# A change to a kernel

A Trainium2 kernel in raw Bass. Each change is traced through the code before it is run; then its result is given, and at the end why.

## The inputs

From the reference program:

~~~python
D_MODEL = 1024
BATCH = 1
SEQ = 256
DEPTH = 2
N_MEM = 256
XA_HEADS = 4
XA_HD = D_MODEL // XA_HEADS
W_A = D_MODEL
H_A = 8
HD_A = W_A // H_A
CONV_A = 4
C_RG = 8.0
W_B = D_MODEL // 2
POOL_WINDOWS = (2, 4, 8, 16)
G_B = len(POOL_WINDOWS)
HD_B = W_B // G_B
IN_AB = 2 * W_A + W_B
OUT_AB = W_A + W_B
CONV_C = 31
D_FF = 3 * D_MODEL
CONV_F = 3
EPS = 1e-6
N_EVEN = (DEPTH + 1) // 2
N_ODD = DEPTH // 2
DEPTH_2 = 1
HEAD_DIM = 64
BLOCK = 128
DIL_PATTERNS = ((128, 1), (512, 4), (2048, 16))
N_DIL_GROUPS = 3
DIL_HEADS_PER_GROUP = 8
DIL_HEADS = N_DIL_GROUPS * DIL_HEADS_PER_GROUP
DIL_WIDTH = DIL_HEADS * HEAD_DIM
DIL_MERGED = DIL_HEADS_PER_GROUP * HEAD_DIM
SWA_WINDOW = 128
SWA_Q_HEADS = 16
SWA_KV_HEADS = 2
SWA_Q_WIDTH = SWA_Q_HEADS * HEAD_DIM
SWA_KV_WIDTH = SWA_KV_HEADS * HEAD_DIM
IN_WIDTHS = (DIL_WIDTH, DIL_WIDTH, DIL_WIDTH, SWA_Q_WIDTH, SWA_KV_WIDTH, SWA_KV_WIDTH, D_MODEL, D_MODEL)
IN_WIDTH = sum(IN_WIDTHS)
MOE_GROUPS = 4
EXPERTS_PER_GROUP = 8
def setup_inputs(seed=0):
    out = dict(first_inputs(seed))
    for name, value in second_inputs(seed + 1).items():
        if name != "x":
            out[name + "_2"] = value
    return out
def setup_inputs(seed=0):
    import zlib
    import numpy as np
    out = dict(_drawn_inputs(seed))
    spreads = {}
    factors = {'a_gate_x_b': 8.0,
     'a_gate_a_b': 8.0,
     'c_norm': 8.501,
     'c_b_pw1': 14.597,
     'c_ln_b': 7.907,
     'c_b_pw2': 2.7,
     'xa_norm': 8.0,
     'xa_mem_norm': 6.512,
     'f_dw_b': 8.106,
     'b_group_2': 8.0,
     'b_router_2': 2.939,
     'c_dw_b': 8.0,
     'c_ln_g': 3.129}
    for name, (base, spread) in spreads.items():
        noise = np.random.default_rng([zlib.crc32(name.encode()), seed]).standard_normal(out[name].shape)
        drawn = base * np.exp(spread * noise) if base else spread * noise
        out[name] = __import__('jax').numpy.asarray(drawn.astype(out[name].dtype))
    for name, factor in factors.items():
        out[name] = (out[name] * factor).astype(out[name].dtype)
    return out
~~~

## The kernel

This version passes the check below. Parts that the changes do not touch are left out, as marked.

~~~python
from contextlib import ExitStack, contextmanager
import numpy as np
import concourse.bass as bass
from concourse import mybir
F32 = mybir.dt.float32
F32R = mybir.dt.float32r
ACT = mybir.ActivationFunctionType
ALU = mybir.AluOpType
AX = mybir.AxisListType
P = 128
T = 256
TT = T // P
D = 1024
KC = D // P
SLAB = 1024
# ... lines 16 to 24 left out
CONV_A, CONV_C, CONV_F = 4, 31, 3
CONV_TAPS = 8
OFF_PE = 2
CW = 4 * (KC - OFF_PE) // 2
XH = 4
POOLS = (2, 4, 8, 16)
RAW = 12
HALF = RAW // 2
RING = 32
SPLIT = 4
# ... lines 35 to 40 left out
S0, _n = {}, 0
for _name, _k in PHASES:
    S0[_name] = _n
# ... lines 44 to 56 left out
USES, USE0 = [], {}
def _uses(name, who):
    USE0[name] = len(USES)
# ... lines 60 to 102 left out
NORMS = {n: i for i, n in enumerate(
    ["ab", "mem", "xa0", "f0", "c", "ln", "xa1", "f1", "final", "mix", "moe", "out"])}
def spread_no(name):
    return NORMS[name] + (name != "out")
PAIRS = {n: i for i, n in enumerate(["q0", "f0", "pw1", "q1", "f1", "win", "moe"])}
ACCS = {n: i for i, n in enumerate(["about", "wo0", "f0", "pw2", "wo1", "f1", "brd", "brs", "wout", "moe"])}
KB = 1024
MAP = [("raw", 48), ("wh", 16), ("wl", 16), ("x", 8), ("ah", 8), ("al", 8), ("mh", 8), ("ml", 8),
       ("yh", 12), ("yl", 12), ("arena", 46), ("konst", 6.5), ("cols", 3.25), ("tmp", 7), ("memr", 1)]
# ... lines 112 to 120 left out
def gate_slab(n):
    return S0["gk"] + 3 * n
def k0_slab(j):
    return S0["gk"] + 3 * (j // 2) + 1 + j % 2
TAP_AT = [6, 8, 9, 11, 13, 15, 16, 18]
SHORT0, SHORT1 = -(-S0["win"] // RAW) * RAW, S0["moe"] // RAW * RAW
def slot_of(s):
    return s % (HALF if SHORT0 <= s < SHORT1 else RAW)
def fills_of(s):
    if s < SHORT0:
        return s // RAW + 1
    if s < SHORT1:
        return SHORT0 // RAW + (s - SHORT0) // HALF + 1
    return s // RAW + 1 + ((SHORT1 - SHORT0) // HALF - (SHORT1 - SHORT0) // RAW if s % RAW < HALF
                           else -((SHORT1 - SHORT0) // RAW))
def back_to_same(s):
    if SHORT0 + HALF <= s < SHORT1 + HALF:
# ... lines 138 to 146 stand in the diff
    def __init__(self, base, step=0, i=None):
        self.base, self.step, self.i = base, step, i
    def __add__(self, k):
        return At(self.base + k, self.step, self.i)
    def of(self, f):
        a = f(self.base)
        if self.i is None:
            return a
        return self.i * (f(self.base + self.step) - a) + a
class Program:
    def __init__(self, eng, chain):
        self.eng, self.chain, self.count, self.last, self.before = eng, chain, {}, None, []
    def done(self, ins, sem=None):
        sem = self.chain if sem is None else sem
        if self.last is not None:
            self.before = self.before[-1:] + [(self.last, self.count[self.last.name])]
        ins.then_inc(sem, 1)
        base, k = self.count.get(sem.name, (None, 0))
        self.count[sem.name] = (base, k + 1)
        self.last = sem
# ... lines 167 to 173 left out
        before = {s.name: self.count.get(s.name, (None, 0))[1] for s in raised}
# ... lines 175 to 183 left out
        self.last = last
def program(nc, stream, cols_in, konst_in, masks_in, x_in, mem_in, router_in, out):
    ctx = ExitStack()
    with ctx:
# ... lines 188 to 191 left out
        def S(name):
            if name not in sems:
                sems[name] = ctx.enter_context(nc.semaphore(name))
            return sems[name]
        raw = sb("raw", "raw", 0, [P, RAW, SLAB])
# ... lines 197 to 204 left out
        yh = sb("yh", "yh", 0, [P, 12, T], F32R)
        yl = sb("yl", "yl", 0, [P, 12, T], F32R)
        mem = sb("mem_t", "arena", 16, [P, KC, T])
# ... lines 208 to 217 left out
        xr = sb("xr", "arena", 0, [P, KC, T])
# ... lines 219 to 254 left out
        idle = max(HALF, S0["moe"] - SHORT1)
        ring = [raw[:, n, :] for n in range(idle, RAW)] + [ring_m[:, n, :] for n in range(4)] + \
            [raw[:, n, :] for n in range(idle)] + [ring_y[:, n, :] for n in range(6)] + \
# ... lines 258 to 282 left out
        pw = [ctx.enter_context(nc.psum_tensor(f"pw{n}", [P, 512], F32)) for n in range(4)]
        acc = [ctx.enter_context(nc.psum_tensor(f"acc{n}", [P, 512], F32)) for n in range(4)]
        def acc_of(n):
            return acc[n // 2][:, (n % 2) * T:(n % 2) * T + T]
# ... lines 287 to 290 left out
        raw_in = [S(f"raw_in{n}") for n in range(RAW)]
        moe_in = [S(f"moe_in{n}") for n in range(RING // 2)]
        w_hi, w_lo_v, w_lo_p = S("w_hi"), S("w_lo_vector"), S("w_lo_pool")
        slab_done, mm_done = S("slab_done"), S("products_done")
        empty_v, empty_a = S("bank_emptied_vector"), S("bank_emptied_scalar")
        acc_full, acc_out = S("sum_full"), S("sum_taken")
        sq_ready, stat_full, ms_ready = S("squares"), S("sums_full"), S("mean_square")
        rstd_ready, diag_ready, bc_full = S("rstd_column"), S("diagonal"), S("spread_full")
        rstd_b_ready = S("rstd_spread")
        pair_hi, pair_lo = S("a_hi"), S("a_lo")
# ... lines 301 to 307 stand in the diff
        def wait_raw(eng, s):
            eng.wait_ge(raw_in[slot_of(s.base)], s.of(lambda n: 16 * fills_of(n)))
        def wait_expert(eng, s):
            m = s + -S0["moe"]
            eng.wait_ge(moe_in[m.base % RING // 2], m.of(lambda n: 32 * (n // RING + 1)))
        def wait_slab(eng, s):
            eng.wait_ge(slab_done, s.of(lambda n: n + 1))
        def wait_emptied(eng, u):
            eng.wait_ge(empty_v if USES[u] == "v" else empty_a, emptied(u))
        def wait_acc(eng, phase, n):
            n |= 1
            if n < KC - 1:
                eng.wait_ge(acc_full, (KC - 1) * ACCS[phase] + n + 1)
# ... lines 321 to 328 left out
        def conv_acc(c):
            return (acc[1], acc[2], acc[3], pw[(USE0["v1"] + 3) % 4])[c % 4]
        def expert_at(n):
            return n % 2, n // 2
        def gu_slab(p):
            return S0["moe"] + (24 * p - 8 if p else 0)
# ... lines 335 to 360 left out
        def _(sp):
            def load(s, d=None):
                b, d = s.base, d or s
                if b >= RAW:
                    was = s + -back_to_same(b)
                    if was.base < S0["moe"] and not unsplit(was.base):
                        wait_split(sp, was)
                    else:
                        wait_slab(sp, was)
                if b == SHORT1 + HALF:
                    sp.wait_ge(S("attn2_hi"), NH)
                src = stream[d.base] if d.i is None else \
                    stream[bass.ds(d.i * d.step + d.base, 1), :, :].rearrange("a p n -> (a p) n")
# ... lines 374 to 386 stand in the diff
                    load(At(late * RAW + j, RAW, i))
            for s in range(SHORT0, SHORT0 + RAW):
                load(At(s))
            with sp.Fori(0, (SHORT1 - SHORT0) // RAW - 1) as i:
                for j in range(RAW):
                    load(At(SHORT0 + RAW + j, RAW, i))
            for s in range(SHORT1, S0["moe"]):
                load(At(s))
            def inputs_at(p):
                return [S0["moe"] + EXPERT * (2 * p + e) + k for e, k in map(expert_at, range(16))]
            def outputs_at(p):
                return [S0["moe"] + EXPERT * (2 * p + e) + 8 + k for e, k in map(expert_at, range(8))]
            def load_expert(m, d):
                n = m.base % RING
                if m.base >= RING:
                    wait_slab(sp, m + (S0["moe"] - RING))
                elif n == 0:
                    sp.wait_ge(S("attn2_hi"), NH)
                elif n == RAW - idle:
                    sp.wait_ge(S("mixed_lo"), KC)
                elif RAW - idle + 4 <= n < RAW + 4:
                    wait_split(sp, At(max(s for s in range(S0["moe"]) if slot_of(s) == n - (RAW - idle) - 4)))
                elif n == RAW + 4:
                    wait_slab(sp, At(S0["moe"] - 1))
                elif n == RING - 2:
                    sp.wait_ge(S("h_turned"), 4)
                src = stream[d.base] if d.i is None else \
                    stream[bass.ds(d.i * d.step + d.base, 1), :, :].rearrange("a p n -> (a p) n")
                sp.dma_start(ring[n], src).then_inc(moe_in[n // 2], 16)
# ... lines 416 to 426 left out
            with sp.If(over > 0):
                wait_slab(sp, At(NSLAB - 1))
                with sp.Fori(0, NE) as i:
                    sp.wait_ge(S("dense_down"), i + 1)
                    for j in range(EXPERT):
                        sp.dma_start(raw[:, j, :], stream[bass.ds(i * EXPERT + (S0["moe"] + j), 1), :, :]
# ... lines 433 to 437 left out
        def _(act):
            A = Program(act, S("scalar_chain"))
            def split(s):
                if s.base >= S0["moe"] or unsplit(s.base):
                    return
# ... lines 443 to 448 stand in the diff
            def squares(src, ready, gain=None, name=None):
                for c in range(KC):
                    ready(c)
                    A.done(act.activation(sq[:, c, :], src[:, c, :], ACT.Square), sq_ready)
                    if gain is not None:
                        A.done(act.activation(ah[:, c, :], src[:, c, :], ACT.Copy, scale=col(gain, c)), pair_hi)
# ... lines 455 to 459 left out
            for c in range(0, KC, 2):
                act.wait_ge(x_landed[c // 4], 16)
                A.done(act.activation(ax[:, c, :], x[:, c, :], ACT.Copy, scale=col("ab_norm", c)), S("x_gained_scalar"))
            act.dma_start(inv[:], konst_in[:, P:P + 4 * T].rearrange("p (g t) -> p g t", g=4)) \
                .then_inc(S("mem_in"), 16)
            act.dma_start(mem[:], mem_in).then_inc(S("mem_in"), 16)
# ... lines 466 to 468 left out
            squares(mem, lambda c: None)
# ... lines 470 to 472 left out
            def mem_hi(l, c):
                act.wait_ge(S("mem_normed"), KC * l + c + 1)
                src = mem1 if l else mem
                A.done(act.activation(mh[:, c, :], src[:, c, :], ACT.Copy, scale=col(f"mem_norm{l}", c)), S("m_hi"))
            def gelu(h):
                wait_emptied(act, USE0["abin"] + 12 + h)
                A.done(act.activation(z[:, h, :], z[:, h, :], ACT.Gelu_apprx_tanh), S("gate_gelu"))
            for n in range(20):
# ... lines 481 to 483 left out
                    act.wait_ge(stat_full, 2)
                if n + 1 in TAP_AT:
                    h = TAP_AT.index(n + 1)
# ... lines 487 to 503 stand in the diff
            for n in range(4):
                split(At(gate_slab(n) + AHEAD))
                if n == 0:
                    gelu(6)
                    gelu(7)
                for h in (2 * n, 2 * n + 1):
                    u = USE0["gk"] + 5 * n + h % 2
# ... lines 511 to 516 left out
                                          scale=0.5), empty_a)
                    A.fence()
                    A.done(act.activation(a_t[:, h, :], t[2 + h % 2][:], ACT.Exp, bias=n4sp[:, h:h + 1],
                                          scale=n4sp[:, h:h + 1]))
# ... lines 521 to 536 stand in the diff
            def row_splits(phase):
                for n in range(dict(PHASES)[phase]):
                    split(At(S0[phase] + n + AHEAD))
            def cross(l):
                name, n_u = f"x{l}", USE0[f"x{l}"]
                for h in range(XH + 1):
# ... lines 543 to 548 left out
                    if h >= 1:
                        for qt in range(TT):
                            k = x_turn(h - 1) + qt
                            act.wait_ge(mm_done, MM0[name] + k + 1)
                            A.done(act.activation(pt[:, (h - 1) % 2, :, qt * P:qt * P + P],
                                                  pw[(n_u + k) % 4][:, 0:T].rearrange("p (a q) -> p a q", a=TT),
                                                  ACT.Copy), empty_a)
                        k = x_turn(h - 1) + 2
                        act.wait_ge(mm_done, MM0[name] + k + 1)
                        A.done(act.activation(yh[:, 2 * h - 2:2 * h, :],
                                              pw[(n_u + k) % 4][:, :].rearrange("p (a q) -> p a q", a=2),
                                              ACT.Copy), S("cross_hi"))
            def glu(name, J):
                base = S0[name]
                def step(j, i=None):
# ... lines 564 to 573 left out
                    A.done(act.activation(yh[:, j % 4, :], hid[:, j % 2, :], ACT.Copy), S("ffn_hid_hi"))
# ... lines 575 to 587 left out
            squares(x, lambda c: wait_new_x(act, "about", c), "xa_norm0")
# ... lines 589 to 598 left out
            def glu_tanh(c):
                wait_emptied(act, USE0["pw1"] + 2 * c + 1)
                tb = t[2 * (c % 2) + 1][:]
                A.done(act.activation(tb, tb, ACT.Tanh, bias=hbc[:, c:c + 1], scale=0.5), S("glu_tanh"))
            def off_taps(lo, hi):
                for m in range(lo, hi):
                    c, k = m % OFF_PE, m // OFF_PE
                    w, src = col("c_dw_w", c * CONV_C + k), hpad[:, c, k:k + T]
# ... lines 607 to 621 left out
            for c in range(OFF_PE, KC):
                wait_slab(act, At(S0["cw"] + 4 * (c // 2 - OFF_PE // 2) + 3))
# ... lines 624 to 718 left out
            act.wait_ge(rstd_ready, NORMS["moe"] + 1)
# ... lines 720 to 743 left out
            def turned_out(p):
                act.wait_ge(S("hidden_turned"), (p + 1).of(lambda n: n))
                A.done(act.activation(ht[:], pw[2][:, :].rearrange("p (n s) -> p n s", n=4), ACT.Copy),
                       S("hidden_turned_out"))
            def back_out(p):
                act.wait_ge(S("slots_turned"), (p + 1).of(lambda n: n))
                A.done(act.activation(back[:, p.base % 2, :], pw[3][:, 0:T], ACT.Copy), S("slots_turned_out"))
# ... lines 751 to 777 left out
            with act.If(over > 0):
                with act.Fori(0, NE) as i:
# ... lines 780 to 784 left out
                    for n in range(2):
                        act.activation(dense_turned[:, 2 * n:2 * n + 2, :],
                                       pw[n][:, :].rearrange("p (c t) -> p c t", c=2), ACT.Copy) \
                            .then_inc(S("dense_turned"), 1)
            squares(x, lambda c: wait_new_x(act, "moe", c))
        @block.gpsimd
# ... lines 791 to 797 stand in the diff
                                          wh[:, s.base % SPLIT, :].bitcast(F32), ALU.subtract), w_lo_p)
            def splits(s, n):
                for k in range(n):
                    split(At(s + k + AHEAD))
            def rstd(name):
                pool.wait_ge(ms_ready, NORMS[name] + 1)
                G.fence()
                G.done(pool.tensor_tensor(rcol, ms, mhalf, ALU.pow), rstd_ready)
# ... lines 806 to 808 left out
            for n in range(20):
                if n + AHEAD >= 20:
                    split(At(S0["abin"] + n + AHEAD))
                if n == 4:
                    rstd("mem")
                if n in (7, 10, 13, 16):
                    g = (n - 7) // 3
                    wait_emptied(pool, USE0["abin"] + g)
                    src = z[:, 16 + g, :]
                    for j in range(g + 1):
                        d, dst = 1 << j, t[2 + j % 2][:]
                        G.fence()
                        G.done(pool.tensor_copy(dst[:, 0:d], src[:, 0:d]))
                        G.done(pool.tensor_tensor(dst[:, d:T], src[:, d:T], src[:, 0:T - d], ALU.add))
                        src = dst
                    G.fence()
# ... lines 825 to 835 stand in the diff
            rstd("xa0")
            for n in range(KC):
                split(At(S0["q0"] + n + AHEAD))
                if n == 3:
                    pool.wait_ge(S("mem_again"), 16)
                    pool.wait_ge(rstd_b_ready, NORMS["mem"] + 1)
                for c in range(2 * n - 6, 2 * n - 4) if 3 <= n < 7 else ():
                    G.done(pool.tensor_tensor(mem1[:, c, :], mem1[:, c, :], mem_rstd[:], ALU.mult),
# ... lines 844 to 846 left out
            def glu(name, J):
                base = S0[name]
                def step(j, i=None):
# ... lines 850 to 857 left out
                    G.done(pool.tensor_tensor(yl[:, j % 4, :], hid[:, j % 2, :], yh[:, j % 4, :].bitcast(F32),
                                              ALU.subtract), S("ffn_hid_lo"))
# ... lines 860 to 862 left out
                with G.loop(trips, {w_lo_p: 6, S("ffn_hid_lo"): 4}, S("ffn_hid_lo")) as i:
# ... lines 864 to 870 left out
            def off_taps(lo, hi):
                for m in range(max(lo, OFF_PE), hi):
                    c = m % OFF_PE
                    pool.wait_ge(S("tap_product"), m + 1)
                    G.fence(OFF_PE - 1)
                    G.done(pool.tensor_tensor(cv[:, c, :], cv[:, c, :], tap[:, m % 4, :], ALU.add), S("tap_added"))
# ... lines 877 to 893 left out
            rstd("moe")
            rstd("out")
        @block.vector
# ... lines 897 to 903 stand in the diff
                                         wh[:, s.base % SPLIT, :].bitcast(F32), ALU.subtract), w_lo_v)
            def splits(s, n):
                for k in range(n):
# ... lines 907 to 916 left out
            def norm_spread(name, dst, bank=0):
                norm_diag(name)
                norm_take(name, dst, bank)
            def norm_take(name, dst, bank=0):
                dve.wait_ge(bc_full, spread_no(name))
                V.fence()
                V.done(dve.tensor_copy(dst, acc[bank][:, T:2 * T]), rstd_b_ready)
                V.fence()
            def pair_lo_parts(pair, gain):
                for c in range(KC):
                    dve.wait_ge(pair_hi, KC * PAIRS[pair] + c + 1)
                    V.done(dve.scalar_tensor_tensor(al[:, c, :], x[:, c, :], col(gain, c),
                                                    ah[:, c, :].bitcast(F32), ALU.mult, ALU.subtract), pair_lo)
            def take_sums(phase, bias=None):
                for c in range(KC):
                    if phase != "moe":
# ... lines 933 to 935 left out
                    if bias is None:
                        ins = dve.tensor_tensor(x[:, c, :], acc_of(c), x[:, c, :], ALU.add)
                    else:
                        ins = dve.scalar_tensor_tensor(x[:, c, :], acc_of(c), col(bias, c), x[:, c, :],
                                                       ALU.add, ALU.add)
                    V.done(ins, acc_out)
            def col_out(name, n, dst, scale=None, by=None, slab=None):
                u = USE0[name] + n
                wait_slab(dve, At(S0[name] + (n if slab is None else slab)))
                b = pw[u % 4][:, 0:T]
                if by is None:
                    ins = dve.tensor_copy(dst, b)
                elif scale is None:
                    ins = dve.tensor_tensor(dst, b, by, ALU.mult)
# ... lines 950 to 991 left out
            def mem_lo(l, c):
                dve.wait_ge(S("m_hi"), KC * l + c + 1)
                src = mem1 if l else mem
                V.done(dve.scalar_tensor_tensor(ml[:, c, :], src[:, c, :], col(f"mem_norm{l}", c),
                                                mh[:, c, :].bitcast(F32), ALU.mult, ALU.subtract), S("m_lo"))
            def xr_taps(h):
                dve.wait_ge(S("xr_first"), h + 1)
                for k in range(1, CONV_A):
                    V.fence()
# ... lines 1001 to 1010 stand in the diff
            for n in range(20):
                if n + AHEAD >= 20:
                    split(At(S0["abin"] + n + AHEAD))
# ... lines 1014 to 1019 left out
                if n == 4:
                    norm_mean("mem")
                if n == 5:
                    norm_diag("mem")
                if n == 6:
                    norm_take("mem", mem_rstd[:])
                if 6 <= n < 10:
                    for c in (2 * n - 12, 2 * n - 11):
# ... lines 1028 to 1035 stand in the diff
                    mem_lo(0, c + 1)
            def v0_out(half):
                wait_slab(dve, At(S0["v0"] + 4 * half + 3))
                for q in range(TT):
                    if half:
                        V.done(dve.tensor_copy(v_m[:, q, 512:1024], pw[(USE0["v0"] + q) % 4][:, :]), empty_v)
                    else:
                        V.done(dve.tensor_copy(v_m[:, q, 0:512], acc[2 + q][:, :]), S("v0_out"))
            def root_input(h):
# ... lines 1045 to 1048 left out
                V.fence()
                V.done(dve.scalar_tensor_tensor(z[:, 8 + h, :], diag[:].rearrange("p a b -> p (a b)"), 1.0,
                                                z[:, 8 + h, :], ALU.add, ALU.mult))
                V.done(dve.scalar_tensor_tensor(xr[:, h, :], t[h % 2][:], 1.0, xr[:, h, :], ALU.add, ALU.mult),
# ... lines 1053 to 1060 stand in the diff
                                         col("b_scale", n), ALU.add, ALU.mult), empty_v)
                root_input(2 * n)
# ... lines 1063 to 1077 stand in the diff
                    split(At(S0["v0"] + n + 1 + AHEAD))
                dve.wait_ge(S("root"), 1)
                V.fence()
                V.done(dve.tensor_tensor(xr[:, n, :], xr[:, n, :], z[:, 8 + n, :], ALU.mult))
                V.fence()
                V.done(dve.tensor_tensor_scan(z[:, 8 + n, :], a_t[:, n, :], xr[:, n, :], 0.0, ALU.mult, ALU.add))
# ... lines 1084 to 1094 stand in the diff
            def values_out(name, half):
                wait_slab(dve, At(S0[name] + 4 * half + 3))
                for q in range(TT):
                    u = USE0[name] + 2 * half + q
# ... lines 1099 to 1102 left out
            def queries(l):
                for n in range(8):
# ... lines 1105 to 1109 left out
                    elif n > 2:
                        col_out(f"q{l}", n, q_t[:, n, :], 1.0 / 16, rstd_b[:])
            def cross(l):
                name, n_u = f"x{l}", USE0[f"x{l}"]
                for h in range(XH + 1):
# ... lines 1115 to 1127 left out
                    if h >= 1:
                        k = x_turn(h - 1) + 2
                        dve.wait_ge(S("cross_hi"), XH * l + h)
                        V.done(dve.tensor_tensor(yl[:, 2 * h - 2:2 * h, :],
                                                 pw[(n_u + k) % 4][:, :].rearrange("p (a q) -> p a q", a=2),
                                                 yh[:, 2 * h - 2:2 * h, :].bitcast(F32), ALU.subtract), empty_v)
            def glu(name, J):
                base, l = S0[name], name[-1]
                def step(j, i=None):
# ... lines 1137 to 1139 left out
                    u = USE0[name] + 2 * j
# ... lines 1141 to 1416 left out
            dve.wait_ge(rstd_ready, NORMS["moe"] + 1)
# ... lines 1418 to 1515 left out
            take_sums("moe")
# ... lines 1517 to 1523 left out
        def _(pe):
            def tile3(dst, s, n, hi, lo, start, stop, **kw):
                w = slice(n * P, n * P + P)
# ... lines 1527 to 1532 stand in the diff
                    for q in range(TT):
                        last = pe.matmul(acc[bank][:, q:q + 1], src[:, c, q * P:q * P + P], ones[:, 0:1],
                                         start=(c == 0 and q == 0), stop=(c == KC - 1), skip_group_check=True)
# ... lines 1536 to 1547 left out
            def col_slab(s, u, hi, lo, wait_n=None, first_ready=None):
# ... lines 1549 to 1551 left out
                for k in range(KC):
                    if first_ready is not None:
                        first_ready(k)
                    last = tile3(pw[u % 4][:, 0:T], s, k, hi[:, k, :], lo[:, k, :], k == 0, k == KC - 1)
                last.then_inc(slab_done, 1)
            def col_phase(name, n, hi, lo, ready=None, hook=None, straight=None, s_off=0, u_off=0):
                s0, u0 = S0[name] + s_off, USE0[name] + u_off
                straight = straight or (8 if n == 8 else 4)
                v0 = emptied(u0 - 1, "v") if u0 else 0
# ... lines 1561 to 1566 left out
                if n > straight:
                    with pe.Fori(0, (n - straight) // 4) as i:
                        for j in range(straight, straight + 4):
                            col_slab(At(s0 + j, 4, i), u0 + j, hi, lo, i * 4 + (v0 + j - 3))
            def row_slab(s, k, first, last):
                wait_split(pe, s)
                for n in range(KC):
                    ins = tile3(acc_of(n), s, n, yh[:, k, :], yl[:, k, :], first and n % 2 == 0, last,
                                skip_group_check=True)
                    if last and n < KC - 1:
                        ins.then_inc(acc_full, 1)
                ins.then_inc(slab_done, 1)
            def row_phase(name, order, ready, norm):
                if ACCS[name]:
                    pe.wait_ge(acc_out, KC * ACCS[name])
                if norm is not None:
                    pe.wait_ge(rstd_b_ready, NORMS[norm] + 1)
                for n, k in enumerate(order):
                    ready(k)
                    row_slab(At(S0[name] + n), k, n == 0, n == len(order) - 1)
            def pair_ready(pair):
                return lambda k: pe.wait_ge(pair_lo, KC * PAIRS[pair] + k + 1)
            def value_slab(s, kk, banks, hi, lo):
                wait_split(pe, s)
                slot = s.base % SPLIT
                for e in range(2):
                    k, w = 2 * kk + e, slice(e * 512, e * 512 + 512)
                    for q in range(TT):
                        dst, tk = banks[q][:, :], slice(q * P, q * P + P)
# ... lines 1596 to 1598 left out
                last.then_inc(slab_done, 1)
# ... lines 1600 to 1606 left out
            def conv(hook):
                drain(USE0["v1"])
                pe.wait_ge(acc_out, KC * ACCS["pw2"])
                pe.wait_ge(rstd_b_ready, NORMS["c"] + 1)
                for n in range(CW):
# ... lines 1612 to 1618 left out
                    for j in range(min(CONV_TAPS, CONV_C - CONV_TAPS * (n % 4))):
                        k = CONV_TAPS * (n % 4) + j
                        for c in (2 * pair, 2 * pair + 1):
                            for half in range(2):
                                src = slice(64 * half, 64 * half + 64)
                                to = 64 * (half ^ c % 2)
                                w = 2 * j * 64 + 64 * (c % 2)
                                ins = pe.matmul(conv_acc(c)[to:to + 64, 0:T], raw[src, slot_of(s.base), w:w + 64],
                                                hpad[src, c, k:k + T], start=(k == 0), stop=(k == CONV_C - 1),
                                                skip_group_check=True)
                    ins.then_inc(slab_done, 1)
# ... lines 1630 to 1685 left out
            def glu(name, J, pair, hook=None):
                base, u0 = S0[name], USE0[name]
                v0 = emptied(u0 - 1, "v")
                drain(u0)
                def bank_free(j, jj, kind):
                    if j < 2:
                        return
                    pe.wait_ge(empty_v, (jj + -2).of(lambda n: v0 + 2 * n + (1 if kind == "g" else 2)))
# ... lines 1694 to 1721 left out
            def abin_hook(k):
# ... lines 1723 to 1726 left out
                if k == 3:
                    pe.wait_ge(rstd_b_ready, NORMS["ab"] + 1)
                    sq_sums("mem")
                if k == 6:
                    norm_spread("mem")
            for n in range(20):
                s, u = At(n), USE0["abin"] + n
# ... lines 1734 to 1736 left out
                for k in range(KC):
                    if n == 0:
                        pe.wait_ge(S("x_gained_vector" if k % 2 else "x_gained_scalar"), k // 2 + 1)
                    last = pe.matmul(pw[u % 4][:, 0:T], raw[:, slot_of(n), k * P:k * P + P], ax[:, k, :],
                                     start=(k == 0), stop=(k == KC - 1))
                last.then_inc(slab_done, 1)
# ... lines 1743 to 1761 stand in the diff
                             None if j else lambda k: pe.wait_ge(S("m_lo"), k + 1))
            pe.wait_ge(rstd_b_ready, NORMS["mem"] + 1)
            for half in range(2):
                if half:
                    for q in range(TT):
                        wait_emptied(pe, USE0["v0"] + q - 4)
                banks = [pw[(USE0["v0"] + q) % 4] if half else acc[2 + q] for q in range(TT)]
# ... lines 1769 to 1776 stand in the diff
                sq_sums(f"xa{l}")
                col_phase(f"q{l}", 8, ah, al, pair_ready(f"q{l}"), spread_hook(f"xa{l}"))
                cross(l)
                row_phase(f"wo{l}", range(8),
                          lambda k: wait_emptied(pe, USE0[f"x{l}"] + x_turn(k // 2) + 2), f"xa{l}")
# ... lines 1782 to 1788 left out
            values(S0["v1"], USE0["v1"], mh, ml, 0, ln_hook)
            values(S0["v1"], USE0["v1"], mh, ml, 1)
            row_phase("pw2", range(8), lambda k: pe.wait_ge(S("ln_lo"), k + 1), "ln")
# ... lines 1792 to 1796 left out
            for b in range(3):
                values(S0["win"] + 32 + 4 * b, USE0["win"] + 32 + 2 * b, ah, al, 0)
            s, u = At(S0["win"] + 44), USE0["win"] + 38
# ... lines 1800 to 1803 left out
            for q in range(TT):
                wait_emptied(pe, u + q - 4)
                dst, slot, tk = pw[(u + q) % 4][:, 0:P], s.base % SPLIT, slice(q * P, q * P + P)
                for k in range(KC):
                    w = slice(k * P, k * P + P)
                    pe.matmul(dst, ah[:, k, tk], wh[:, slot, w], start=(k == 0), stop=False)
                    pe.matmul(dst, ah[:, k, tk], wl[:, slot, w], start=False, stop=False)
                    last = pe.matmul(dst, al[:, k, tk], wh[:, slot, w], start=False, stop=(k == KC - 1))
            last.then_inc(slab_done, 1)
            def fill(m, k):
                for phase, n in FILLS[m][k:k + 1]:
                    if phase == "win":
# ... lines 1816 to 1819 left out
                        for k in range(KC):
                            last = tile3(pw[3][:, 0:T], s, k, ah[:, k, :], al[:, k, :], k == 0, k == KC - 1)
                        last.then_inc(slab_done, 1)
# ... lines 1823 to 1832 left out
            def scores(m, g):
# ... lines 1834 to 1840 left out
                for qt in range(TT):
                    for e in range(2):
                        qc, kc, half = heads_at(kind, heads_of(m)[e], g)
                        last = pe.matmul(score_bank(m, g, e)[:, keys_of(qt)], q2[half:half + 64, qc, qt * P:qt * P + P],
                                         k2[half:half + 64, kc, 0:P * (qt + 1)], start=True, stop=True,
                                         skip_group_check=True)
# ... lines 1847 to 1872 left out
            drain(USE0["win"] + 41)
# ... lines 1874 to 1914 left out
            row_phase("wout", range(8), lambda k: pe.wait_ge(S("mixed_lo"), k + 1), None)
# ... lines 1916 to 1945 left out
            def both(s, stationary, bank, first, last):
                wait_expert(pe, s)
                for h in range(2):
                    for e in range(2):
                        rows = slice(CAP * e, CAP * e + CAP)
                        ins = pe.matmul(pw[bank + h][rows, :], stationary(e),
                                        ring[(s.base + e - S0["moe"]) % RING][:, 512 * h:512 * h + 512], start=first, stop=last,
                                        skip_group_check=True)
                        if h == 1:
                            ins.then_inc(slab_done, 1)
# ... lines 1956 to 1975 left out
            def scatter(p, i):
# ... lines 1977 to 1979 left out
                for c in range(KC):
                    for part in (ye_hi, ye_lo):
                        last = pe.matmul(acc_of(c), part[:, c * P:c * P + P], back[:, p % 2, :],
                                         start=False, stop=(p == PAIRS_E - 1 and part is ye_lo),
                                         skip_group_check=True)
# ... lines 1985 to 2119 left out
def _layout(i):
# ... lines 2121 to 2139 left out
    about = _row_slabs(a["ab_w_out"][0])[[8, 9, 10, 11, 0, 1, 2, 3, 4, 5, 6, 7]]
# ... lines 2141 to 2203 left out
~~~

## The check

Each version is built for the chip and then run in the instruction-level simulator with its race detector on. The run must end, and the outputs must be finite and agree with the reference within bounds. A version can fail by a data race, a semaphore race, a deadlock, NaN or inf, wrong values, a read of memory that it has not written, or a refusal by the build. The simulator fills memory that was never written with NaN and refuses most reads of bytes that still belong to an earlier tile. The race detector takes semaphore waits and drains, with what follows from them, as order. Queue order serves between TensorE's matmuls and transposes, except in the row-tile case below; on another engine it does not order a compute instruction's write after an earlier compute instruction's read, whatever the distance. It also counts as data races, when nothing orders them, two engines on one PSUM bank and 32-partition quadrant, reads included; two matmuls from different row tiles of one tiling mode into one bank and quadrant; and two Pool instructions in which different Q7 cores both read or both write the same 16 partitions, the cores being counted from each operand's start partition. A wait on an engine's compute instruction covers its earlier compute instructions. Most reads of SBUF or PSUM bytes last written under another tensor's name are refused, padding included.

## Change 1, to the kernel above

~~~diff
--- before.py
+++ after.py
@@ -138,9 +138,15 @@
         return HALF
     return SHORT1 - SHORT0 + RAW if SHORT1 + HALF <= s < SHORT1 + RAW else RAW
 def unsplit(s):
-    return s < S0["gk"] or S0["cw"] <= s < S0["cw"] + CW
+    if S0["gk"] <= s < S0["v0"]:
+        return (s - S0["gk"]) % 3 == 0
+    return s < S0["gk"] or S0["about"] <= s < S0["q0"] or S0["cw"] <= s < S0["cw"] + CW
 def split_no(s):
-    return s - S0["gk"] - (0 if s < S0["cw"] else CW)
+    if s < S0["v0"]:
+        return s - S0["gk"] - (s - S0["gk"] + 2) // 3
+    if s < S0["about"]:
+        return s - S0["gk"] - 4
+    return s - S0["gk"] - 4 - 12 - (0 if s < S0["cw"] else CW)
 def ffn0(name):
     return FJ * int(name[-1])
 class At:
@@ -301,7 +307,7 @@
         x_landed = [S("x_in0"), S("x_in1")]
         block = ctx.enter_context(nc.Block())
         def wait_split(eng, s):
-            if s.base % 2 == 0:
+            if split_no(s.base) % 2 == 0:
                 eng.wait_ge(w_lo_v, s.of(lambda n: split_no(n) // 2 + 1))
             else:
                 eng.wait_ge(w_lo_p, s.of(lambda n: (split_no(n) + 1) // 2))
@@ -374,13 +380,13 @@
                 sp.dma_start(raw[:, slot_of(b), :], src).then_inc(raw_in[slot_of(b)], 16)
             for half in range(2):
                 sp.dma_start(x[:, 4 * half:4 * half + 4, :], x_in[:, 4 * half:4 * half + 4, :]).then_inc(x_landed[half], 16)
-            for s in range(3 * RAW):
+            for s in range(6 * RAW):
                 load(At(s))
-            early, late = S0["cw"] // RAW - 2, -(-(S0["cw"] + CW) // RAW) + 1
+            early, late = S0["cw"] // RAW - 5, -(-(S0["cw"] + CW) // RAW) + 1
             with sp.Fori(0, early) as i:
                 for j in range(RAW):
-                    load(At(3 * RAW + j, RAW, i))
-            for s in range((early + 3) * RAW, late * RAW):
+                    load(At(6 * RAW + j, RAW, i))
+            for s in range((early + 6) * RAW, late * RAW):
                 load(At(s))
             with sp.Fori(0, SHORT0 // RAW - late) as i:
                 for j in range(RAW):
@@ -443,6 +449,8 @@
                 wait_raw(act, s)
                 if S0["v1"] <= s.base < S0["v1"] + SPLIT:
                     wait_slab(act, s + -(SPLIT + CW))
+                elif S0["q0"] <= s.base < S0["q0"] + SPLIT:
+                    wait_slab(act, s + -(SPLIT + 12))
                 elif s.base >= S0["gk"] + SPLIT:
                     wait_slab(act, s + -SPLIT)
                 A.done(act.activation(wh[:, s.base % SPLIT, :], raw[:, slot_of(s.base), :], ACT.Copy), w_hi)
@@ -487,17 +495,9 @@
                     wait_emptied(act, USE0["abin"] + 4 + h)
                     A.done(act.activation(xr[:, h, :], z[:, 8 + h, :], ACT.Identity, bias=col("a_conv_b", h),
                                           scale=col("a_conv_w", h * CONV_A + CONV_A - 1)), S("xr_first"))
-                if n - 1 in TAP_AT:
-                    h = TAP_AT.index(n - 1)
-                    act.wait_ge(S("xr_ready"), h + 1)
-                    A.done(act.activation(yh[:, h, :], xr[:, h, :], ACT.Copy), S("xr_hi"))
                 if 8 <= n < 12:
                     mem_hi(0, 2 * n - 16)
                     mem_hi(0, 2 * n - 15)
-                if n in (9, 12, 15, 18):
-                    g = n // 3 - 3
-                    act.wait_ge(S("pooled"), g + 1)
-                    A.done(act.activation(yh[:, 8 + g, :], z[:, 16 + g, :], ACT.Copy), S("pooled_hi"))
                 if n >= 14:
                     gelu(n - 14)
             act.wait_ge(S("decay"), 1)
@@ -521,16 +521,12 @@
                     A.done(act.activation(z[:, 8 + h, :], t[2 + h % 2][:], ACT.Tanh, bias=p4sp[:, h:h + 1],
                                           scale=p4sp[:, h:h + 1]), S("gates_through"))
                     split(At(k0_slab(h) + AHEAD))
-                wait_emptied(act, USE0["gk"] + 5 * n + 2)
-                A.done(act.activation(yh[:, 8 + n, :], z[:, 16 + n, :], ACT.Copy), S("yb_hi"))
             split(At(S0["v0"] + AHEAD))
             act.wait_ge(S("root_in"), 8)
             A.done(act.activation(z[:, 8:16, :], z[:, 8:16, :], ACT.Sqrt, scale=0.25), S("root"))
             for n in range(8):
                 if n < 7:
                     split(At(S0["v0"] + n + 1 + AHEAD))
-                act.wait_ge(S("ya_ready"), n + 1)
-                A.done(act.activation(yh[:, n, :], xr[:, n, :], ACT.Copy), S("ya_hi"))
             for n in range(8):
                 split(At(S0["about"] + n + AHEAD))
             act.dma_start(masks[:], masks_in).then_inc(S("masks_in"), 16)
@@ -791,7 +787,7 @@
         def _(pool):
             G = Program(pool, S("pool_chain"))
             def split(s):
-                if s.base >= S0["moe"] or unsplit(s.base) or s.base % 2 == 0:
+                if s.base >= S0["moe"] or unsplit(s.base) or split_no(s.base) % 2 == 0:
                     return
                 pool.wait_ge(w_hi, s.of(lambda n: split_no(n) + 1))
                 G.done(pool.tensor_tensor(wl[:, s.base % SPLIT, :], raw[:, slot_of(s.base), :],
@@ -825,11 +821,6 @@
                     G.done(pool.tensor_tensor(src, src, inv[:, g, :], ALU.mult))
                     G.fence()
                     G.done(pool.tensor_tensor(z[:, 16 + g, :], src, z[:, 16 + g, :], ALU.subtract), S("pooled"))
-                if n in (10, 13, 16, 19):
-                    g = (n - 10) // 3
-                    pool.wait_ge(S("pooled_hi"), g + 1)
-                    G.done(pool.tensor_tensor(yl[:, 8 + g, :], z[:, 16 + g, :], yh[:, 8 + g, :].bitcast(F32),
-                                              ALU.subtract), S("pooled_lo"))
             splits(S0["gk"], 12)
             splits(S0["v0"], 8)
             splits(S0["about"], 12)
@@ -897,7 +888,7 @@
         def _(dve):
             V = Program(dve, S("vector_chain"))
             def split(s):
-                if s.base >= S0["moe"] or unsplit(s.base) or s.base % 2 == 1:
+                if s.base >= S0["moe"] or unsplit(s.base) or split_no(s.base) % 2 == 1:
                     return
                 dve.wait_ge(w_hi, s.of(lambda n: split_no(n) + 1))
                 V.done(dve.tensor_tensor(wl[:, s.base % SPLIT, :], raw[:, slot_of(s.base), :],
@@ -1001,10 +992,6 @@
                     V.done(dve.scalar_tensor_tensor(xr[:, h, k:T], z[:, 8 + h, 0:T - k],
                                                     col("a_conv_w", h * CONV_A + CONV_A - 1 - k), xr[:, h, k:T],
                                                     ALU.mult, ALU.add), S("xr_ready") if k == CONV_A - 1 else None)
-            def xr_lo(h):
-                dve.wait_ge(S("xr_hi"), h + 1)
-                V.done(dve.tensor_tensor(yl[:, h, :], xr[:, h, :], yh[:, h, :].bitcast(F32), ALU.subtract),
-                       S("xr_lo"))
             def slab_out(s, u, dst):
                 wait_slab(dve, At(s))
                 V.done(dve.tensor_copy(dst, pw[u % 4][:, 0:T]), empty_v)
@@ -1028,8 +1015,6 @@
                         V.done(dve.tensor_tensor(mem[:, c, :], mem[:, c, :], mem_rstd[:], ALU.mult), S("mem_normed"))
                 if n in TAP_AT:
                     xr_taps(TAP_AT.index(n))
-                if n - 2 in TAP_AT:
-                    xr_lo(TAP_AT.index(n - 2))
                 if n in (10, 12, 14, 17):
                     c = 2 * (10, 12, 14, 17).index(n)
                     mem_lo(0, c)
@@ -1053,8 +1038,6 @@
                        S("root_in"))
             for n in range(4):
                 split(At(gate_slab(n) + AHEAD))
-                if n == 0:
-                    xr_lo(7)
                 u = USE0["gk"] + 5 * n
                 wait_slab(dve, At(gate_slab(n)))
                 V.done(dve.tensor_scalar(z[:, 16 + n, :], pw[(u + 2) % 4][:, 0:T], col("b_group_b", n),
@@ -1063,15 +1046,8 @@
                 slab_out(k0_slab(2 * n), u + 3, k_t[:, 2 * n, :])
                 split(At(k0_slab(2 * n) + AHEAD))
                 root_input(2 * n + 1)
-                dve.wait_ge(S("yb_hi"), n + 1)
-                V.done(dve.tensor_tensor(yl[:, 8 + n, :], z[:, 16 + n, :], yh[:, 8 + n, :].bitcast(F32),
-                                         ALU.subtract), S("yb_lo"))
                 split(At(k0_slab(2 * n + 1) + AHEAD))
                 slab_out(k0_slab(2 * n + 1), u + 4, k_t[:, 2 * n + 1, :])
-            def ya_lo(n):
-                dve.wait_ge(S("ya_hi"), n + 1)
-                V.done(dve.tensor_tensor(yl[:, n, :], xr[:, n, :], yh[:, n, :].bitcast(F32), ALU.subtract),
-                       S("ya_lo"))
             split(At(S0["v0"] + AHEAD))
             for n in range(8):
                 if n < 7:
@@ -1084,11 +1060,8 @@
                 V.fence()
                 dve.wait_ge(S("gate_gelu"), n + 1)
                 V.done(dve.tensor_tensor(xr[:, n, :], z[:, 8 + n, :], z[:, n, :], ALU.mult), S("ya_ready"))
-                if n:
-                    ya_lo(n - 1)
                 if n == 4:
                     v0_out(0)
-            ya_lo(7)
             v0_out(1)
             splits(S0["about"], 12)
             take_sums("about")
@@ -1527,6 +1500,8 @@
                 pe.matmul(dst, wh[:, s.base % SPLIT, w], hi, start=start, stop=False, **kw)
                 pe.matmul(dst, wl[:, s.base % SPLIT, w], hi, start=False, stop=False, **kw)
                 return pe.matmul(dst, wh[:, s.base % SPLIT, w], lo, start=False, stop=stop, **kw)
+            def tile1(dst, s, n, src, start, stop, **kw):
+                return pe.matmul(dst, raw[:, slot_of(s.base), n * P:n * P + P], src, start=start, stop=stop, **kw)
             def norm_sums(name, src, ready, bank):
                 for c in range(KC):
                     ready(min(c + 1, KC - 1) if c == 0 else c)
@@ -1743,19 +1718,17 @@
                 abin_hook(n)
             for n in range(4):
                 s, u = At(gate_slab(n)), USE0["gk"] + 5 * n
-                wait_split(pe, s)
+                wait_raw(pe, s)
                 for e in range(2):
                     h = 2 * n + e
                     wait_emptied(pe, u + e - 4)
-                    pe.wait_ge(S("xr_lo"), h + 1)
+                    pe.wait_ge(S("xr_ready"), h + 1)
                     for g in range(2):
-                        last = tile3(pw[(u + e) % 4][:, g * T:g * T + T], s, 2 * e + g, yh[:, h, :], yl[:, h, :],
-                                     True, True)
+                        last = tile1(pw[(u + e) % 4][:, g * T:g * T + T], s, 2 * e + g, xr[:, h, :], True, True)
                     last.then_inc(S("gate_products"), 1)
                 wait_emptied(pe, u + 2 - 4)
-                pe.wait_ge(S("pooled_lo"), n + 1)
-                tile3(pw[(u + 2) % 4][:, 0:T], s, 4, yh[:, 8 + n, :], yl[:, 8 + n, :], True, True) \
-                    .then_inc(slab_done, 1)
+                pe.wait_ge(S("pooled"), n + 1)
+                tile1(pw[(u + 2) % 4][:, 0:T], s, 4, z[:, 16 + n, :], True, True).then_inc(slab_done, 1)
                 for j in (2 * n, 2 * n + 1):
                     wait_emptied(pe, u + 3 + j % 2 - 4)
                     col_slab(At(k0_slab(j)), u + 3 + j % 2, mh, ml, None,
@@ -1769,8 +1742,19 @@
                 for kk in range(4):
                     value_slab(At(S0["v0"] + 4 * half + kk), kk, banks, mh, ml)
             pe.wait_ge(S("v0_out"), TT)
-            row_phase("about", [8, 9, 10, 11, 0, 1, 2, 3, 4, 5, 6, 7],
-                      lambda k: pe.wait_ge(S("yb_lo"), k - 7) if k >= 8 else pe.wait_ge(S("ya_lo"), k + 1), "mem")
+            for n in range(12):
+                s = At(S0["about"] + n)
+                wait_raw(pe, s)
+                if n < 4:
+                    wait_emptied(pe, USE0["gk"] + 5 * n + 2)
+                else:
+                    pe.wait_ge(S("ya_ready"), n - 3)
+                for c in range(KC):
+                    last = tile1(acc_of(c), s, c, z[:, 16 + n, :] if n < 4 else xr[:, n - 4, :],
+                                 n == 0 and c % 2 == 0, n == 11, skip_group_check=True)
+                    if n == 11 and c < KC - 1:
+                        last.then_inc(acc_full, 1)
+                last.then_inc(slab_done, 1)
             def spread_hook(name):
                 return lambda k=1: norm_spread(name) if k == 1 else None
             def cross_layer(l):
~~~

### Trace

**Step 1. Hunks in order.**
- `unsplit`/`split_no`: every third slab of gk, and all 12 of about, leave the wh/wl path; split numbers shift.
- `wait_split` and both `split`s: parity comes from `split_no`, so w_lo_v/w_lo_p work is redealt.
- SP: straight loads go from 3*RAW to 6*RAW, `early` drops by 3.
- ACT `split`: q0..q0+3 wait on slab s-16.
- ACT abin: the `xr_ready` and `pooled` waits and the copies into yh go.
- ACT gk/v0: the yb and ya copies, with waits on emptied and `ya_ready`, go.
- Pool: `pooled_lo` work goes. DVE: `xr_lo`, `yb_lo`, `ya_lo` go.
- PE: `tile1` reads raw, xr and z directly in F32; the gate slabs and about use it, with `wait_raw`, `xr_ready`, `pooled`, `ya_ready`.

**Step 2. Numbering.** abin has 20 slabs and gk 12, so gk=20, v0=32, about=40, q0=52. `split_no`: 21→1-1=0, 22→2-1=1, 24→4-2=2, 25→5-2=3, 27→4, 28→5, 30→6, 31→11-4=7, 32→8, 39→15, 52→32-16=16. There is no gap. From 32 on the offset is even (20+4, then 36, CW=12), so parity equals that of s and loop steps of 12 keep it. Slab 22 is number 1: Pool makes it, and PE waits w_lo_p >= 1. The numbering is sound.

**Step 3. Reuse of wh/wl slots.** Split 27 uses slot 3, and waits on slab 23, which is unsplit; earlier PE slabs precede it, so the wait is only stronger. Split 52 uses slot 0; its last user is slab 36 = 52-16, as the new `wait_slab(act, s + -(SPLIT + 12))` says. Slab 55 gives 39. Closed.

**Step 4. Loads.** First straight trip with a wait: s=12 waits slab 0. s=32 has was=20, unsplit, so slab 20. s=33 has was=21, w_lo_v >= 1. s=34 has was=22, w_lo_p >= 1. s=63 has was=51, slab 51. The loop starts at 72 with was=60, past 52, where `split_no` is linear. The total (early+6)*RAW equals the former one. Is there a cycle? Split 52 needs raw 52, hence slab 40, which needs DVE's yb output and `v0_out`; DVE gives both before `splits(S0["about"], 12)`. No cycle appears.

**Step 5. New PE operands.** `tile1` takes raw F32 and xr/z F32, one dtype on both sides, 256 columns, inside one bank. xr[h] is complete at `xr_ready` h+1, incremented on k=CONV_A-1. `root_input` rewrites xr[h] only from t, which ACT fills from that head's gate products, so PE has read xr by then. z[16+n] is rewritten by DVE after `wait_slab(dve, At(gate_slab(n)))`, which covers PE's read. In about, n=0 waits the emptying of use gk+2, the very instruction that writes z[16]; n=4 waits `ya_ready` 1 for xr[0], n=11 waits 8 for xr[7]. The accumulators start at n==0 with even c, and `acc_full` rises for c=0..6, as before. The rstd wait dropped with `row_phase` stands already ahead of v0. These reads are ordered.

**Step 6. What the removed waits also ordered.** In abin, Pool's pooling uses scratch: `d, dst = 1 << j, t[2 + j % 2][:]`. At n=16, g=3: j=0 writes t[2], j=1 writes t[3], j=2 writes t[2], j=3 reads t[2] and writes t[3]; then `src` = t[3] is multiplied and subtracted, raising `pooled` to 4. In gk, ACT uses the same two tiles: `t[2 + h % 2][:]` is the input of its Exp and Tanh, and h=0 uses t[2], h=1 t[3]. The gate activation just above, ending `scale=0.5), empty_a)`, empties the product bank, so it is ACT that fills that tile.

Formerly ACT at n=18 did `act.wait_ge(S("pooled"), g + 1)` with g=3, hence pooled >= 4, before any gk write. Is ACT still ordered behind Pool's g=3 work?

**Step 7. Search for another path.**
- ACT's gate product for h=0: PE waits raw 20, emptied banks and `xr_ready` 1. None comes from Pool's pooling; `xr_taps` waits only on `xr_first`.
- The slab-20 end waits `pooled` >= 1, which covers g=0 only. Even if ACT's split ahead waits slab 20, g=3 needs 4.
- Slab 21 is split number 0, made by DVE; its PE wait brings no Pool work.
- Slab 22 is the first Pool split. Pool emits it after g=3 if AHEAD is 4 or 3 (n=18 or 19, past n=16). ACT reaches the heads h=0 and h=1 before any wait on slab 22: splits 24 and 25 wait slabs 20 and 21.
- Raw loads up to 31 wait slabs below 20. A load that waits on slab 22's wl is 34.
- mem_hi waits `mem_normed`, which reaches Pool only through `rstd("mem")` at n=4, ahead of g=0.
- `gelu` waits on bank emptying alone.
- The maker of `decay` and the waits just before the gate activation are left out; none printed reaches `pooled` 4.

ACT's write of t[2] at h=0, and of t[3] at h=1, thus has no printed order behind Pool's reads and writes of those tiles. The architecture page of the Trainium skill says engines run in parallel and synchronise only through semaphores, so program position gives nothing.

**Step 8. Remaining places.** ACT's `ya_ready` waits are gone and the about splits return at once, so `act.dma_start(masks[:], masks_in)` is issued earlier. The place of `masks` is left out, so no finding rests there. PE's later read of xr similarly depends on what overlays arena 0 and when; those lines are left out too. The removed semaphores appear in no printed remaining wait.

**Step 9. Weighing.** Numbering, slots, loads and the new direct reads hold. The fault is the lost `pooled` >= 4 wait on ACT, which also protected t[2] and t[3] from reuse. In simulated time Pool probably finishes well before, so values would likely stay right, but the detector counts order, not timing. The forecast is a data race between Pool's pooling scratch and ACT's gate tiles, unless a left-out wait in the gate loop covers it.

Verdict before the run: it fails with a data race (chance of passing: 12 in 100).

### Result

The version failed with a data race.

~~~text
RaceCondition: Single-core race (core 0)
WRITE(t2_120) without proper synchronization with prior op READ(t2_120) which is Pool instruction #25, but this WRITE is only synchronized with Pool instructions through #7.
Prior Instruction I-3870 :  PL TensorTensor wait:S[pool_chain]>=15 out=[dt.float32@z_70_set+4608:[[5120, 128], [1, 256]]] in=[dt.float32@t2_120_set:[[256, 128], [1, 256]], dt.float32@z_70_set+4608:[[5120, 128], [1, 256]]] op=AluOpType.subtract  update:S[pooled]++1
Current Instruction I-1915 : ACT Activation out=[dt.float32@t2_120_set:[[256, 128], [1, 256]]] in=[dt.float32@pw0_set+256:[[512, 128], [1, 256]], dt.float32@small_125_set+48:[[128, 128], [1, 1]], 0.5, 0] func=ActivationFunctionType.Tanh  update:S[bank_emptied_scalar]++1
~~~

## Trying a fix

Steps 6 and 7 found this: ACT's Tanh writes `t[2]` unordered behind Pool. Offset 4608 is 18*256, hence `z[:, 18, :]`: the reported reader is g=2's final subtract. A wait for `pooled` >= 4 before the gate loop covers g=2 and g=3, hence both scratch tiles.

~~~diff
--- before.py
+++ after.py
@@ -501,4 +501,5 @@
                 if n >= 14:
                     gelu(n - 14)
+            act.wait_ge(S("pooled"), 4)
             act.wait_ge(S("decay"), 1)
             for n in range(4):
~~~

Pool raises `pooled` to 4 on g=3's final subtract, after every pooling use of `t[2]` and `t[3]`, so ACT's gate writes are ordered. A cycle is unlikely: the earlier kernel made ACT wait for the same count at n=18, before the gate loop. What remains is a fault the first one hid: the masks load may now come earlier than its bytes allow, or a left-out overlay may meet PE's direct reads of `xr` and `z`. Chance of passing: 70 in 100.

The patched version passed the check.

The run bears out the cause: with the wait for `pooled` >= 4 the race is gone, and nothing hidden by it appeared, so the forecast's doubt about the masks load drew no complaint (not run on a chip). The patch cures the fault with one real wait. It also stands before `gelu(6)` and `gelu(7)`, which do not need it. All direct PE reads stay.

## Why change 1 failed

Before the change, ACT ran `act.wait_ge(S("pooled"), g + 1)` at n=9, 12, 15 and 18. Those waits served the copies into `yh`, but also kept ACT off Pool's scratch tiles.

The deciding rule, from the Trainium skill's architecture page, is that engines synchronise only through semaphores, and unsynchronised access to one memory is a real hazard. A chip could therefore let ACT overwrite t[2] before Pool reads it (not run).

The trace in hindsight. The forecast was right, by the true cause. Steps 6 and 7 decided it, and both hold.

Step 6 followed g=3, while the race reported is at g=2; the same missing wait leaves both unordered. Its inference that ACT fills that tile is confirmed. Step 7 rested on an unprinted AHEAD and on unseen lines before the gate activation; the result shows that none of them covers the reported read. Step 8's `masks` doubt drew no complaint in the patched version. Step 9's "values would likely stay right" was a guess and stays open.

To carry over. When a change deletes a semaphore wait, list every buffer the awaited engine touched before that increment, scratch tiles included. Then check that each later conflicting access, on the waiting engine or on one ordered through it, still has an order behind it.
